# A change to a kernel

A Trainium2 kernel in Tile. Each change is traced through the code before it is run; then its result is given, and at the end why.

## The inputs

From the reference program:

~~~python
D_MODEL = 2048
BATCH = 1
SEQ = 256
DEPTH = 2
N_MIXERS = 2
N_ATTN_LAYERS = (DEPTH + N_MIXERS - 1) // N_MIXERS
N_RNN_LAYERS = DEPTH // N_MIXERS
GRID_W = 64
ROPE_THETA = 10000.0
HEAD_DIM = 128
N_Q_HEADS = D_MODEL // HEAD_DIM
N_KV_HEADS = 4
GQA_GROUP = N_Q_HEADS // N_KV_HEADS
Q_BLOCK = 128
ROPE_AXIS_DIM = HEAD_DIM // 2
ROPE_FREQS = ROPE_AXIS_DIM // 2
QKV_DIM = (N_Q_HEADS + 2 * N_KV_HEADS) * HEAD_DIM
D_RNN = D_MODEL
RNN_BLOCK_W = 256
RNN_BLOCKS = D_RNN // RNN_BLOCK_W
CONV_W = 4
CONV_LEFT = 2
CONV_RIGHT = CONV_W - 1 - CONV_LEFT
LRU_C = 8.0
D_FF = -(-8 * D_MODEL // (3 * 256)) * 256
EPS = 1e-6
kernel_name = "hybrid_axial_gqa_rglru_encoder"
_drawn_inputs = setup_inputs
def setup_inputs(seed: int = 0) -> dict:
    key = jax.random.key(seed)
    ks = jax.random.split(key, 24)
    f32 = jnp.float32
    def nrm(k, shape, fan_in):
        return jax.random.normal(k, shape, f32) * (fan_in ** -0.5)
    def small(k, shape, scale=0.01):
        return jax.random.normal(k, shape, f32) * scale
    u = jax.random.uniform(ks[15], (N_RNN_LAYERS, 2, D_RNN), f32, minval=0.9, maxval=0.999)
    s_lam = u ** (1.0 / LRU_C)
    rnn_lambda = jnp.log(s_lam) - jnp.log1p(-s_lam)
    return {
        "x": jax.random.normal(ks[0], (BATCH, SEQ, D_MODEL), f32),
        "norm_mix": 1.0 + small(ks[1], (DEPTH, D_MODEL), 0.02),
        "norm_ffn": 1.0 + small(ks[2], (DEPTH, D_MODEL), 0.02),
        "attn_w_qkv": nrm(ks[3], (N_ATTN_LAYERS, D_MODEL, QKV_DIM), D_MODEL),
        "attn_q_gain": 1.0 + small(ks[4], (N_ATTN_LAYERS, HEAD_DIM), 0.02),
        "attn_k_gain": 1.0 + small(ks[5], (N_ATTN_LAYERS, HEAD_DIM), 0.02),
        "attn_w_o": nrm(ks[6], (N_ATTN_LAYERS, N_Q_HEADS * HEAD_DIM, D_MODEL), N_Q_HEADS * HEAD_DIM),
        "rnn_w_in": nrm(ks[7], (N_RNN_LAYERS, D_MODEL, 2 * D_RNN), D_MODEL),
        "rnn_conv_w": nrm(ks[8], (N_RNN_LAYERS, CONV_W, D_RNN), CONV_W),
        "rnn_conv_b": small(ks[9], (N_RNN_LAYERS, D_RNN)),
        "rnn_w_a": nrm(ks[10], (N_RNN_LAYERS, 2, RNN_BLOCKS, RNN_BLOCK_W, RNN_BLOCK_W), RNN_BLOCK_W),
        "rnn_b_a": small(ks[11], (N_RNN_LAYERS, 2, D_RNN)),
        "rnn_w_i": nrm(ks[12], (N_RNN_LAYERS, 2, RNN_BLOCKS, RNN_BLOCK_W, RNN_BLOCK_W), RNN_BLOCK_W),
        "rnn_b_i": small(ks[13], (N_RNN_LAYERS, 2, D_RNN)),
        "rnn_lambda": rnn_lambda,
        "rnn_w_out": nrm(ks[14], (N_RNN_LAYERS, D_RNN, D_MODEL), D_RNN),
        "ffn_w_gate": nrm(ks[16], (DEPTH, D_MODEL, D_FF), D_MODEL),
        "ffn_w_up": nrm(ks[17], (DEPTH, D_MODEL, D_FF), D_MODEL),
        "ffn_w_down": nrm(ks[18], (DEPTH, D_FF, D_MODEL), D_FF),
    }
def setup_inputs(seed=0):
    import zlib
    import numpy as np
    out = dict(_drawn_inputs(seed))
    spreads = {}
    factors = {'norm_mix': 3.765,
     'norm_ffn': 2.669,
     'attn_q_gain': 8.0,
     'attn_k_gain': 8.0,
     'rnn_b_a': 44.938,
     'rnn_b_i': 32.626,
     'rnn_conv_b': 3.228}
    for name, (base, spread) in spreads.items():
        noise = np.random.default_rng([zlib.crc32(name.encode()), seed]).standard_normal(out[name].shape)
        drawn = base * np.exp(spread * noise) if base else spread * noise
        out[name] = __import__('jax').numpy.asarray(drawn.astype(out[name].dtype))
    for name, factor in factors.items():
        out[name] = (out[name] * factor).astype(out[name].dtype)
    return out
~~~

## The kernel

This version passes the check below.

~~~python
from contextlib import ExitStack
from functools import partial
import numpy as np
import concourse.bacc as bacc
import concourse.bass as bass
import concourse.tile as tile
from concourse import mybir
from concourse._compat import with_exitstack
from concourse.bass_utils import run_bass_kernel_spmd
F32 = mybir.dt.float32
F32R = mybir.dt.float32r
AF = mybir.ActivationFunctionType
ALU = mybir.AluOpType
AX = mybir.AxisListType
P = 128
S = 256
D = 2048
KT = D // P
NQ = 16
NKV = 4
GROUP = NQ // NKV
NBLK = 8
DFF = 5632
PARTS = [8, 8, 8, 8, 12]
UNIT = 4
SEVEN = (0, 1, 2, 4, 5, 6)
FEWER = {0: (0, 5, 6), 1: (4, 5, 6), 2: (1, 4, 5, 6)}
HALF = 8
CHUNK = HALF * P
WIDE = 512
RING = 5
MORE = 2
RAWS = 3
SCRATCH = 8192
NW = D // WIDE
COMMON = {"ssq", "nm", "nr", "rsq_s"}
EPS = 1e-6
LRU_C = 8.0
GRID_W = 64
WARM = 10
FIRST = 41
ONES = 2
NORM = 9
SPREAD = 26
ROTATE = (6, 10, 14, 18)
KEYS = (46, 49, 52, 55)
USUAL = (17, 22, 18, 9, 9)
EARLY = (32, 31, 30, 28, 26, 24)
LATE = ((10, 23, 15, 13, 9), (5, 18, 17, 9, 5))
GATE_BUFS = 4
FRONT = 5
WHEN = (18, 25, 32, 39, 42, 46, 50, 54, 58, 60, 62, 64, 66, 70, 74)
WHEN_FIRST = (37, 40, 44, 48, 51, 54, 58, 61, 63, 65, 67, 69, 71, 75, 79)
WHEN_LAST = (5, 9, 13, 17, 19, 20, 21, 24, 24, 25, 26, 27, 33, 39, 39)
PK = {}
_o = 0
for _n, _w in (
    ("norm_mix", 32), ("gains", 2), ("norm_ffn", 32), ("conv_w", 64), ("conv_b", 16),
    ("b_a", 32), ("b_i", 32), ("lam", 32),
):
    PK[_n] = _o
    _o += _w
PKW = _o
PK0 = 34
AXES = [64 * a + 32 * h + f for h in range(2) for a in range(2) for f in range(32)]
@with_exitstack
def trunk(ctx, tc, w, out):
    nc = tc.nc
    act, dve, pool, pe, sync = nc.scalar, nc.vector, nc.gpsimd, nc.tensor, nc.sync
    cst = ctx.enter_context(tc.tile_pool(name="cst", bufs=1))
    wp = ctx.enter_context(tc.tile_pool(name="wp", bufs=3))
    xp = ctx.enter_context(tc.tile_pool(name="xp", bufs=16))
    tp = ctx.enter_context(tc.tile_pool(name="tp", bufs=2))
    scope = [tp]
    ps_a = ctx.enter_context(tc.tile_pool(name="ps_a", bufs=4, space=bass.MemoryType.PSUM))
    ps_m = ctx.enter_context(tc.tile_pool(name="ps_m", bufs=4, space=bass.MemoryType.PSUM))
    uid = [0]
    def nm(s):
        uid[0] += 1
        return f"{s}_{uid[0]}"
    def tmp(tag, shape=(P, S), dt=F32, bufs=2):
        pl = tp if tag in COMMON else scope[-1]
        return pl.tile(list(shape), dt, tag=tag, name=nm(tag), bufs=bufs)
    newest = {}
    def follow(i, j):
        tc.add_manual_dep(
            i.ins, j.ins.name,
            mybir.DependencyInfo(mybir.DependencyClass.NoSync, mybir.DependencyReason.DATA),
            reason="order",
        )
    ring, held, ft, ahead, tail, parted = [0], [], [], [], [], []
    def parts(shape):
        n = ring[0] = (ring[0] + 1) % (RING + MORE)
        if ft and n >= RING:
            return [scope[-1].tile(shape, F32R, tag="x" + t, name=nm(t), bufs=MORE) for t in ("hi", "lo")]
        return [wp.tile(shape, F32R, tag=t, name=nm(t), bufs=RING) for t in ("hi", "lo")]
    used = [0]
    def landing(shape):
        n = used[0] = (used[0] + 1) % (RING + RAWS)
        if ft and n >= RING:
            return scope[-1].tile(shape, F32, tag="xraw", name=nm("raw"), bufs=RAWS)
        return wp.tile(shape, F32, tag="raw", name=nm("raw"), bufs=RING)
    def behind(key, i):
        if key in newest:
            follow(i, newest[key])
        newest[key] = i
        for rule in [rule for rule in ahead if key == rule[2]]:
            rule[0] -= 1
            if rule[0] == 0:
                follow(i, rule[1])
                ahead.remove(rule)
    def load_half(src, pieces=1, then=None, transfers=1):
        raw = landing([P, CHUNK])
        hi, lo = parts([P, CHUNK])
        n = src.shape[1]
        for i in range(0, n, n // transfers):
            to = raw.rearrange("p (a b) -> p a b", a=n)[:, i : i + n // transfers, :]
            newest["load"] = sync.dma_start(out=to, in_=src[:, i : i + n // transfers, :])
        for i in range(pieces):
            sl = slice(i * CHUNK // pieces, (i + 1) * CHUNK // pieces)
            if i == pieces - 1 and then:
                then()
            behind("cast", act.copy(hi[:, sl], raw[:, sl]))
            behind("rest", dve.tensor_tensor(lo[:, sl], raw[:, sl], hi[:, sl].bitcast(F32), ALU.subtract))
        for rule in held:
            rule[0] -= 1
            if rule[0] < 0:
                follow(newest[rule[1]], rule[2])
        return hi, lo
    def load_seven(srcs, soon):
        raw = [landing([P, 2, WIDE]) for _ in range(2)]
        for r, src in zip(raw, srcs):
            sync.dma_start(out=r, in_=src)
        (b11, b21), (t1, b22) = ([r[:, j, :] for j in range(2)] for r in raw)
        got = {}
        def two(src, names):
            hi, lo = parts([P, 2, WIDE])
            behind("cast", act.copy(hi, src))
            behind("rest", dve.tensor_tensor(lo, src, hi[:].bitcast(F32), ALU.subtract))
            for j, name in enumerate(names):
                got[name] = hi[:, j, :], lo[:, j, :]
        def combine(o, x, y, op, hi, lo):
            behind("rest", dve.tensor_tensor(o, x, y, op))
            behind("cast", act.copy(hi, o))
            return lambda: behind("rest", dve.tensor_tensor(lo, o, hi.bitcast(F32), ALU.subtract))
        if soon:
            behind("rest", dve.tensor_tensor(t1, b11, t1, ALU.add))
        else:
            pool.dma_start(out=t1, in_=b11, accum_op=ALU.add)
        two(raw[0], ("b11", "b21"))
        two(raw[1], ("t1", "b22"))
        if tail:
            tail.pop(0)()
        one = [tmp(t, (P, WIDE), F32R) for t in ("ohi", "olo")]
        hi, lo = parts([P, 2, WIDE])
        got["t2"] = tuple(one)
        got["t3"], got["t4"] = ((hi[:, j, :], lo[:, j, :]) for j in range(2))
        t2 = b22
        rests = [
            combine(t2, t1, b22, ALU.add, *got["t2"]),
            combine(b11, t2, b11, ALU.subtract, *got["t3"]),
            combine(b21, t2, b21, ALU.add, *got["t4"]),
        ]
        while parted:
            follow(parted.pop(), newest["cast"])
        for rest in rests:
            rest()
        return got
    def halves(src):
        return [src[:, a : a + HALF, :] for a in range(0, KT, HALF)]
    def pairs(src):
        return [src[c] for c in range(src.shape[0])]
    def out_order(src, late=1):
        groups = [pairs(src[g]) for g in range(NW)]
        return sum([g[:-late] for g in groups[:2]] + [g[-late:] for g in groups[:2]] + groups[2:], [])
    def ffn_plan():
        at = np.cumsum([0] + PARTS) // UNIT
        plan = [("unit", i) for i in range(at[1])]
        for p in range(len(PARTS) - 1):
            for n, i in enumerate(range(at[p + 1], at[p + 2])):
                plan.append(("unit", i))
                plan += [("down", (p, g)) for g in range(2 * n, min(2 * n + 2, NW))]
        return plan
    def ffn_order(l):
        seq = []
        for what, i in ffn_plan():
            if what == "down":
                seq += pairs(w[f"w_down{l}_{i[0]}"][i[1]])
                continue
            both = [(w[f"w_gate{l}"][i, c], w[f"w_up{l}"][i, c]) for c in range(KT // 2)]
            seq += sum(([b] if c in (FEWER.get(i, SEVEN)) else list(b) for c, b in enumerate(both)), [])
        return seq + out_order(w[f"w_down{l}_{len(PARTS) - 1}"], UNIT // 2)
    order = [w["w_k"][i] for i in range(2 * KT // 4)]
    order += pairs(w["w_v"][0]) + sum((halves(w["w_q"][h]) for h in range(NQ)), [])
    order += out_order(w["w_o"]) + ffn_order(0)
    for b in range(-1, NBLK):
        xin = range(2 * b + 2, 2 * b + 4) if b + 1 < NBLK else []
        yin = range(KT + 2 * b, KT + 2 * b + 2) if b >= 0 else []
        both = [halves(w["w_in"][c]) for c in (*xin, *yin)]
        order += sum(zip(*both), ()) if b < 0 else sum(both, [])
    order += out_order(w["w_out"]) + ffn_order(1)
    taken, stock = [0], []
    def half():
        return stock.pop(0) if stock else bring()
    def bring():
        n = taken[0]
        taken[0] += 1
        if n == 0:
            return load_half(order[n], 2, first_x, 2)
        if n < KT // 2 and n % 2 == 0:
            load_x(2 * n, 4)
        if n == KT // 2 - 2:
            load_tables()
        got = load_seven(order[n], all(isinstance(o, bass.AP) for o in order[n - 3 : n])) if isinstance(order[n], tuple) else load_half(order[n], 2 if n == 1 else 1)
        g = n - KT // 2 - 1
        if 0 <= g < NW:
            sl = slice(g * WIDE, (g + 1) * WIDE)
            follow(sync.dma_start(out=x_tm[:, :, sl], in_=w["xt"][:, :, sl]), newest["load"])
        g -= 1
        if 0 < g <= NW:
            follow(newest["cast"], newest["square"])
        if 0 <= g < NW:
            token_squares(g)
        return got
    def narrow():
        hi, lo = half()
        return [(hi[:, i * P : (i + 1) * P], lo[:, i * P : (i + 1) * P]) for i in range(HALF)]
    clock = [0]
    waiting = []
    def later(delay, fn):
        waiting.append((clock[0] + delay, fn))
    def step():
        clock[0] += 1
        due = [i for i, (t, _) in enumerate(waiting) if t <= clock[0]]
        if due:
            waiting.pop(due[0])[1]()
    def flush():
        while waiting:
            waiting.pop(0)[1]()
    def new_acc():
        return ps_a.tile([P, 2 * S], F32, tag="acc", name=nm("acc"))
    TURNED = ((0, 0), (0, 1), (1, 1), (1, 0))
    def blocks(acc, wt, xs, k0, total=KT):
        for i in range(0, len(wt), 2):
            last = k0 + i + 2 == total
            for n, (j, part) in enumerate(TURNED):
                k, w, stop = k0 + i + j, wt[i + j][part], last and n == 3
                if part:
                    pe.matmul(acc[:, S:], w, xs[k][:, :S], start=False, stop=stop)
                else:
                    pe.matmul(acc, w, xs[k], start=(k == 0), stop=stop)
                if n % 2:
                    step()
    def project(xs):
        acc = new_acc()
        for k0 in range(0, len(xs), HALF):
            blocks(acc, narrow(), xs, k0, len(xs))
        return acc
    def three(o, hi, lo, x, start, stop):
        pe.matmul(o, hi, x[:, :S], start=start, stop=False)
        pe.matmul(o, hi, x[:, S:], start=False, stop=False)
        pe.matmul(o, lo, x[:, :S], start=False, stop=stop)
    def project_both(xs):
        banks = [new_acc() for _ in range(2)]
        for k0 in range(0, KT, HALF):
            wts = [narrow() for _ in banks]
            for i in range(0, HALF, HALF // 2):
                for bank, wt in zip(banks, wts):
                    blocks(bank, wt[i : i + HALF // 2], xs, k0 + i)
        return banks
    def block(xs, k, a):
        return tuple(xs[k][:, s + a * P : s + (a + 1) * P] for s in (0, S))
    def product(o, x, wt, start, stop):
        (xh, xl), (wh, wl) = x, wt
        pe.matmul(o, xh, wh, start=start, stop=False)
        pe.matmul(o, xl, wh, start=False, stop=False)
        step()
        pe.matmul(o, xh, wl, start=False, stop=stop)
        step()
    def wide(accs, xs, k0, total, fresh=None):
        hi, lo = half()
        fresh = fresh or (k0 == 0, k0 == 0)
        for n in range(4):
            j, a = (n % 2, n // 2) if k0 + 2 == total else (n // 2, n % 2)
            part = [t[:, j * WIDE : (j + 1) * WIDE] for t in (hi, lo)]
            product(accs[a], block(xs, k0 + j, a), part, j == 0 and fresh[a], k0 + j == total - 1)
    def wide_project(xs, total, bank=new_acc):
        accs = [bank() for _ in range(2)]
        for k0 in range(0, total, 2):
            wide(accs, xs, k0, total)
        return accs
    def add_residual(g, accs, norm, store=False, scale=None):
        for a in range(2):
            o = x_tm[:, a, g * WIDE : (g + 1) * WIDE]
            if scale is None:
                dve.tensor_tensor(o, o, accs[a], ALU.add)
            else:
                dve.scalar_tensor_tensor(o, accs[a], scale[:, a : a + 1], o, ALU.mult, ALU.add)
            if store:
                sync.dma_start(out=out[:, a, g * WIDE : (g + 1) * WIDE], in_=o)
        if norm is not None:
            norm.add(g)
    def groups(xs, total, ready, between, done):
        front = [[new_acc() for _ in range(2)] for _ in range(2)]
        for accs in front:
            for k0 in range(0, ready, 2):
                wide(accs, xs, k0, total)
        between()
        for g in range(NW):
            for k0 in range(ready, total, 2) if g < 2 else ():
                wide(front[g], xs, k0, total)
            done(g, front[g] if g < 2 else wide_project(xs, total))
    def output(xs, norm, close):
        def between():
            flush()
            close()
        groups(xs, KT, KT - 2, between, partial(add_residual, norm=norm))
    def evac(acc, tag):
        t = tmp(tag, bufs=4)
        act.copy(t, acc[:, S:])
        dve.tensor_tensor(t, acc[:, :S], t, ALU.add)
        return t
    def split(dst, src, eng=dve):
        (eng.copy if eng is act else eng.tensor_copy)(dst[:, :S], src)
        newest["split"] = dve.tensor_tensor(dst[:, S:], src, dst[:, :S].bitcast(F32), ALU.subtract)
    x_tm = cst.tile([P, 2, D], F32, tag="x", name="x")
    ident = cst.tile([P, P], F32, tag="ident", name="ident")
    pk = cst.tile([P, PKW], F32, tag="pk", name="pk")
    at = ctx.enter_context(ExitStack())
    ap = at.enter_context(tc.tile_pool(name="ap", bufs=2))
    scope.append(ap)
    xq = [ap.tile([P, 4, S], F32, tag=f"xq{k}", name=f"xq{k}", bufs=1) for k in range(KT // 4)]
    cn = ap.tile([P, 2 * S], F32, tag="cn", name="cn", bufs=1)
    ones = cst.tile([P, P], F32, tag="ones", name="ones")
    act.dma_start(out=pk[:, :PK0], in_=w["pk"][:, :PK0])
    pool.memset(ones, 1.0)
    idle = ps_m.tile([P, P], F32, tag="pm", name=nm("pm"))
    for i in range(WARM):
        pe.matmul(idle, ones, ones, start=True, stop=True)
    rope_c, rope_s = cn[:, :S], cn[:, S:]
    def col(name, i):
        o = PK[name] + i
        return pk[:, o : o + 1]
    def turn_blocks(src, engines, own=None, spread=None):
        turned = tmp("one", (P, 2, WIDE), bufs=1)
        own = tmp("two", (P, 2, WIDE), bufs=1) if own is None else own
        dve.transpose(turned, src)
        t = own.rearrange("p a (b c) -> p (a b) c", c=S)
        def move(i):
            of = turned[32 * i : 32 * i + 32].rearrange("p a (k j c) -> p k a j c", k=4, j=4)
            for j in range(4):
                to = t[32 * j : 32 * j + 32].rearrange("p k (a i c) -> p k a i c", a=2, i=4)
                eng = engines[(4 * i + j) % len(engines)]
                m = (eng.copy if eng is act else eng.tensor_copy)(to[:, :, :, i, :], of[:, :, :, j, :])
                if spread is not None:
                    behind("cast", m)
        for i in range(4):
            move(i) if spread is None else spread.append(partial(move, i))
        return t
    class Norm:
        def __init__(self, gname, gofs):
            self.g = (gname, gofs)
            self.xs = []
            self.ss = tmp("ssq", (P, 2, NW))
            self.forms = {}
        def scale(self, src):
            k = len(self.xs)
            g = col(self.g[0], self.g[1] + k)
            t = xp.tile([P, 2 * S], F32R, tag="xg", name=nm("xg"), bufs=16)
            newest["xh"] = act.activation(t[:, :S], src, AF.Copy, scale=g)
            newest["xl"] = dve.scalar_tensor_tensor(
                t[:, S:], src, g, t[:, :S].bitcast(F32), ALU.mult, ALU.subtract
            )
            self.xs.append(t)
        def square(self, g, a):
            sq = tmp("nsq" if not ft else "form", (P, WIDE), bufs=1 if not ft else 2)
            o = x_tm[:, a, g * WIDE : (g + 1) * WIDE]
            return act.activation(sq, o, AF.Square, accum_out=self.ss[:, a, g : g + 1])
        def add(self, g):
            for a in range(2):
                self.square(g, a)
            if g == NW - 1:
                self.finish()
            self.turn(g, (act, pool) if g < NW - 1 else (dve, act, dve, pool))
            if g == NW - 1 and self.g[0] == "norm_mix":
                held.extend([[4, "cast", newest["xh"]], [4, "rest", newest["xl"]]])
        def turn(self, g, engines):
            t = turn_blocks(x_tm[:, :, g * WIDE : (g + 1) * WIDE], engines)
            for k in range(4):
                self.scale(t[:, k, :])
            for i in range(2):
                if self.g[0] == "norm_ffn" and 2 * g + i in SEVEN:
                    self.form(2 * g + i, t[:, 2 * i : 2 * i + 2, :])
        def form(self, c, src):
            v, t = (tmp("form", (P, 2 * S)).rearrange("p (a b) -> p a b", a=n) for n in (2, 4))
            for j in range(2):
                act.activation(v[:, j, :], src[:, j, :], AF.Copy, scale=col(self.g[0], self.g[1] + 2 * c + j))
            (a11, a21), (a12, a22) = ([v[:, j, a * P : (a + 1) * P] for a in range(2)] for j in range(2))
            for i, x, y, op in (
                (0, a21, a22, ALU.subtract), (1, a11, a21, ALU.subtract),
                (2, t[:, 0, :], a11, ALU.subtract), (3, a12, t[:, 2, :], ALU.add),
            ):
                pool.tensor_tensor(t[:, i, :], x, y, op)
            hi, lo = (tmp(f"f{n}", (P, 4, P), F32R, bufs=len(SEVEN)) for n in "hl")
            act.copy(hi, t)
            dve.tensor_tensor(lo, t, hi[:].bitcast(F32), ALU.subtract)
            self.forms[c] = [(hi[:, i, :], lo[:, i, :]) for i in range(4)]
        def mean(self):
            ms = tmp("nm", (P, 2))
            dve.tensor_reduce(ms, self.ss, AX.X, ALU.add)
            return ms
        def finish(self):
            ms = self.mean()
            dve.tensor_scalar(ms, ms, 1.0 / D, EPS, ALU.mult, ALU.add)
            self.r = rsqrt(ms, "nr")
        def spread(self):
            dg, pst = tmp("dg", bufs=1), ps_m.tile([P, 2 * S], F32, tag="pm", name=nm("pm"))
            for a in range(2):
                sl = slice(a * P, a * P + P)
                dve.tensor_scalar(dg[:, sl], ident, self.r[:, a : a + 1], None, ALU.mult)
                pe.matmul(pst[:, sl], ones, dg[:, sl], start=True, stop=True)
            self.row = tmp("row", bufs=1)
            act.copy(self.row, pst[:, :S])
    def rsqrt(v, tag):
        shape = v.shape
        r = tmp(tag, shape)
        t = tmp("rsq_t" if shape[1] == S else "rsq_s", shape)
        table_act(t, v, AF.Ln)
        table_act(r, t, AF.Exp, scale=-0.5)
        dve.tensor_tensor(t, v, r, ALU.mult)
        dve.scalar_tensor_tensor(t, t, -0.5, r, ALU.mult, ALU.mult)
        dve.scalar_tensor_tensor(r, t, 1.5, r, ALU.add, ALU.mult)
        return r
    prev = [None]
    def table_op(i):
        if prev[0] is not None:
            follow(i, prev[0])
        prev[0] = i
    def table_act(*a, **k):
        table_op(act.activation(*a, **k))
    def ln_exp_tables():
        table_op(act.preload_act_table_set("natural_log_exp_and_others"))
    sync.dma_start(out=xq[0][:, :2, :], in_=w["x"][:, :2, :])
    ln_exp_tables()
    n0 = Norm("norm_mix", 0)
    def load_x(k0, n):
        a = k0 % 4
        sync.dma_start(out=xq[k0 // 4][:, a : a + n, :], in_=w["x"][:, k0 : k0 + n, :])
        for k in range(k0, k0 + n):
            n0.scale(xq[k // 4][:, k % 4, :])
    def first_x():
        for k in range(2):
            n0.scale(xq[0][:, k, :])
        follow(newest["xh"], newest["cast"])
        load_x(2, 2)
    eb = ap.tile([P, S], F32, tag="eb", name="eb", bufs=1)
    ebt = ap.tile([P, 2], F32, tag="ebt", name="ebt", bufs=1)
    gq = ap.tile([P, 1], F32, tag="gq", name="gq", bufs=1)
    rope = []
    r_t = []
    def token_squares(g):
        for a in range(2):
            newest["square"] = n0.square(g, a)
            follow(newest["square"], newest["cast"])
    def load_tables():
        sync.dma_start(out=cn, in_=w["cn"][:, : 2 * S])
        sync.dma_start(out=ident, in_=w["cn"][:, 2 * S :])
        dve.tensor_scalar(gq, col("gains", 0), float(P) ** -0.5, None, ALU.mult)
        tabs = [ap.tile([P, S], F32, tag=f"rope{k}", name=f"rope{k}", bufs=1) for k in range(2)]
        for t, src in zip(tabs, (rope_c, rope_s)):
            act.activation(t, src, AF.Copy, scale=gq)
        for src in (rope_c, rope_s):
            act.activation(src, src, AF.Copy, scale=col("gains", 1))
        rope.extend([tabs, (rope_c, rope_s)])
    def first_rms():
        ms = n0.mean()
        dve.tensor_scalar(ebt, ms, EPS / D, EPS * EPS, ALU.mult, ALU.add)
        dg = eb
        for a in range(2):
            dve.tensor_scalar(dg[:, a * P : (a + 1) * P], ident, ebt[:, a : a + 1], None, ALU.mult)
        dve.tensor_scalar(ms, ms, 1.0 / D, EPS, ALU.mult, ALU.add)
        r_t.append(rsqrt(ms, "rt0"))
        keys_values()
        def over_tokens():
            pst = ps_m.tile([P, 2 * S], F32, tag="pm", name=nm("pm"))
            for a in range(2):
                sl = slice(a * P, a * P + P)
                pe.matmul(pst[:, sl], ones, dg[:, sl], start=True, stop=True)
            act.copy(eb, pst[:, :S])
        later(ONES, over_tokens)
    k_acc = [new_acc() for _ in range(NKV)]
    for i in range(2 * KT // 4):
        wt = narrow()
        for k in (0, 2):
            for j in range(2):
                blocks(k_acc[2 * (i % 2) + j], wt[4 * j + k : 4 * j + k + 2], n0.xs, 4 * (i // 2) + k)
    later(FIRST, first_rms)
    def rope_sum(y, tabs, dst, eng=pool):
        c, s = tabs
        b = tmp("hb")
        for i in range(2):
            j = 1 - i
            eng.tensor_tensor(b[64 * j : 64 * j + 64], y[64 * i : 64 * i + 64], s[64 * i : 64 * i + 64], ALU.mult)
        eng.tensor_tensor(dst, y, c, ALU.mult)
        eng.tensor_tensor(dst, dst, b, ALU.add)
    def key(h, acc):
        y = evac(acc, "hy")
        sq = tmp("hsq" if h < 2 else "hq")
        pair = tmp("pr", (P, 2, S)) if h % 2 == 0 else None
        kf.extend([pair[:, i, :] for i in range(2)] if pair is not None else [])
        def rotate():
            act.activation(sq, y, AF.Square)
            rope_sum(y, rope[1], kf[h], dve)
        def stage():
            pst = ps_m.tile([P, 2 * S], F32, tag="pm", name=nm("pm"))
            pe.matmul(pst[:, :S], ones, sq, start=True, stop=True)
            v = tmp("fg")
            dve.scalar_tensor_tensor(v, pst[:, :S], 1.0 / P, eb, ALU.mult, ALU.add)
            dve.tensor_tensor(kf[h], kf[h], rsqrt(v, "fu"), ALU.mult)
            split(kT[h], kf[h])
        later(ROTATE[h], rotate)
        later(KEYS[h], stage)
    kf = []
    kT, vt, v_all = [], [], []
    def keys_values():
        kv = [ap.tile([P, 2, 2 * S], F32R, tag=f"xq{k}", name=f"kv{k}", bufs=1) for k in range(KT // 4)]
        kT.extend(kv[h // 2][:, h % 2, :] for h in range(NKV))
        v_all.extend(t.rearrange("p h (a b d) -> p a b h d", a=2, b=2) for t in kv[2:])
        vt.extend(v_all[h // 2][:, :, :, h % 2, :] for h in range(NKV))
    for h in range(NKV):
        key(h, k_acc[h])
    for a, acc in enumerate(wide_project(n0.xs, KT)):
        r = r_t[0][:, a : a + 1]
        for src, v in zip(acc.rearrange("p (t h d) -> t p h d", t=2, h=2), v_all):
            act.activation(v[:, 0, a], src, AF.Copy, scale=r)
            dve.scalar_tensor_tensor(v[:, 1, a], src, r, v[:, 0, a].bitcast(F32), ALU.mult, ALU.subtract)
    sync.dma_start(out=pk[:, PK0:], in_=w["pk"][:, PK0:])
    def attend(h, acc, dst):
        late = h >= NQ - 1
        eng = dve if late else pool
        d_sum, d_sc, d_turn, d_val, d_split = LATE[h - NQ] if h >= NQ - 2 else USUAL
        if h < len(EARLY):
            d_sc = EARLY[h]
        g = h // GROUP
        y = evac(acc, "hy")
        q = tmp("hq")
        rope_sum(y, rope[0], q, eng)
        qs = tmp("qs", (P, 2 * S), F32R)
        ms = tmp("ms", (P, 2))
        factor = []
        def sums():
            yt = ps_m.tile([P, 2, P], F32, tag="pm", name=nm("pm"))
            for a in range(2):
                pe.transpose(yt[:, a, :], y[:, a * P : (a + 1) * P], ident)
            for a in range(2):
                act.activation(yt[:, a, :], yt[:, a, :], AF.Square, accum_out=ms[:, a : a + 1])
            v = tmp("hv2", (P, 2))
            dve.scalar_tensor_tensor(v, ms, 1.0 / P, ebt, ALU.mult, ALU.add)
            factor.append(rsqrt(v, "hf2"))
        def scores():
            sc = ps_m.tile([P, 2, S], F32, tag="pm", name=nm("pm"))
            for a in range(2):
                three(sc[:, a, :], qs[:, a * P : (a + 1) * P], qs[:, S + a * P : S + (a + 1) * P], kT[g], True, True)
            f = factor.pop()
            mx = tmp("mx", (P, 2))
            dve.tensor_reduce(mx, sc, AX.X, ALU.max, negate=True)
            ahead.append([4, dve.tensor_tensor(mx, mx, f, ALU.mult), "rest"])
            pr = tmp("pr", (P, 2, S))
            sm = tmp("sm", (P, 2))
            for a in range(2):
                o = slice(a, a + 1)
                table_act(pr[:, a, :], sc[:, a, :], AF.Exp, bias=mx[:, o], scale=f[:, o], accum_out=sm[:, o])
            rs = tmp("rs", (P, 2))
            ahead.append([5, dve.reciprocal(rs, sm), "rest"])
            for a in range(2):
                divided = act.activation(pr[:, a, :], pr[:, a, :], AF.Copy, scale=rs[:, a : a + 1])
            ahead.append([5, divided, "cast"])
            def turn():
                pt = ps_m.tile([P, 2, S], F32, tag="pm", name=nm("pm"))
                for b in range(2):
                    for a in range(2):
                        pe.transpose(pt[:, b, a * P : (a + 1) * P], pr[:, a, b * P : (b + 1) * P], ident)
                pT = tmp("pT", (P, 2, 2 * S), F32R)
                ahead.append([4, act.copy(pT[:, :, :S], pt), "cast"])
                rest = dve.tensor_tensor(pT[:, :, S:], pt, pT[:, :, :S].bitcast(F32), ALU.subtract)
                ahead.append([4, rest, "rest"])
                def values():
                    po = ps_m.tile([P, 2 * S], F32, tag="pm", name=nm("pm"))
                    for b in range(2):
                        three(po[:, :S], vt[g][:, 0, b, :], vt[g][:, 1, b, :], pT[:, b, :], b == 0, b == 1)
                    split(dst, po[:, :S], act)
                later(d_val, values)
            later(d_turn, turn)
        later(d_split, partial(split, qs, q))
        later(d_sum, sums)
        later(d_sc, scores)
    def act_four():
        return xp.tile([P, UNIT, 2 * S], F32R, tag="act", name=nm("act"), bufs=4)
    def act_tiles(n):
        return [t[:, i, :] for t in [act_four() for _ in range(n // UNIT)] for i in range(UNIT)]
    o_t = act_tiles(NQ)
    for h in range(NQ):
        attend(h, project(n0.xs), o_t[h])
    cs = cst.tile([P, 32], F32, tag="cs", name="cs")
    ncs = cst.tile([P, 32], F32, tag="ncs", name="ncs")
    def decay_constants():
        lam = pk[:, PK["lam"] : PK["lam"] + 32]
        e, s, s2, q = (tmp(f"lr{i}", (P, 32), bufs=1) for i in range(4))
        dve.tensor_scalar(s, lam, -1.0, None, ALU.mult)
        dve.tensor_tensor(e, lam, s, ALU.max)
        table_act(e, e, AF.Exp, scale=-1.0)
        dve.tensor_scalar(s2, e, 2.0, None, ALU.add)
        dve.reciprocal(s2, s2)
        dve.tensor_tensor(e, e, s2, ALU.mult)
        dve.tensor_tensor(s2, e, e, ALU.mult)
        dve.tensor_scalar(q, s2, 2.0 / 15.0, 2.0 / 13.0, ALU.mult, ALU.add)
        for d in (11, 9, 7, 5, 3, 1):
            dve.tensor_tensor(q, q, s2, ALU.mult)
            dve.tensor_scalar(q, q, 2.0 / d, None, ALU.add)
        dve.tensor_tensor(q, q, e, ALU.mult)
        dve.scalar_tensor_tensor(q, s, 0.0, q, ALU.max, ALU.add)
        dve.tensor_scalar(cs, q, LRU_C, None, ALU.mult)
        dve.tensor_scalar(ncs, q, -LRU_C, None, ALU.mult)
    def begin_ffn():
        scope.pop()
        ft.append(ExitStack())
        scope.append(ft[0].enter_context(tc.tile_pool(name="fp", bufs=2)))
    def end_attention():
        decay_constants()
        at.close()
        begin_ffn()
    nf = Norm("norm_ffn", 0)
    output(o_t, nf, end_attention)
    def ffn(norm, nxt):
        def bank():
            return ps_m.tile([P, 2 * S], F32, tag="pm", name=nm("pm"))
        def unit(seven, beside, engines, soon, early):
            xs, r = norm.xs, [norm.r[:, a : a + 1] for a in range(2)]
            m1, p5, p6, p7 = (bank() for _ in range(4))
            c11, c21, c12, c22 = (new_acc() for _ in range(4))
            new = [m1, p5, p7, p6, c11, c21, c12, c22]
            def fresh(o):
                n = len(new)
                new[:] = [b for b in new if b is not o]
                return len(new) < n
            one, h = (tmp(n, (P, 2, WIDE), bufs=1) for n in ("one", "two"))
            (base, u), (v, x) = ([t[:, a, :] for a in range(2)] for t in (one, h))
            def sums():
                follow(act.copy(base, m1), newest["cast"])
                first = dve.tensor_tensor(u, base, p6, ALU.add)
                if early:
                    follow(first, newest["rest"])
                dve.tensor_tensor(v, u, p5, ALU.subtract)
                dve.tensor_tensor(u, u, p7, ALU.add)
                ahead.append([2, dve.tensor_tensor(x, u, p5, ALU.subtract), "rest"])
            for c in range(KT // 2):
                if c not in seven:
                    for pair in ((c11, c21), (c12, c22)):
                        wide(pair, xs, 2 * c, KT, [fresh(o) for o in pair])
                        if tail and pair[0] is c11 and (c > seven[-1] or tail[0] in wholes):
                            tail.pop(0)()
                        if pair[0] is c11 and c == seven[-1] + 1:
                            stock.extend([bring() for _ in range(3 if early else 0)])
                            sums()
                    continue
                wt, end = half(), c == seven[-1]
                n1, n3, n2, n4 = norm.forms[c]
                a11, a12, a22 = block(xs, 2 * c, 0), block(xs, 2 * c + 1, 0), block(xs, 2 * c + 1, 1)
                for o, y, b in (
                    (m1, a11, "b11"), (c11, a12, "b21"), (p5, n1, "t1"), (c12, n4, "b22"),
                    (p6, n2, "t2"), (p7, n3, "t3"), (c21, a22, "t4"),
                ):
                    product(o, y, wt[b], fresh(o), end and any(o is m for m in (m1, p5, p7, p6)))
            for o, y, b in ((base, base, c11), (u, u, c21)):
                features = dve.tensor_tensor(o, y, b, ALU.add)
            for a, (o, y, b) in enumerate(((base, v, c12), (u, x, c22))):
                table_act(o, o, AF.Silu, scale=r[a])
                last = dve.tensor_tensor(y, b, y, ALU.subtract)
            dve.tensor_tensor(h, h, one, ALU.mult)
            ahead.extend([[1 if soon else 3, features, "rest"], [2 if soon else 4, last, "rest"]])
            t, ht = act_four(), turn_blocks(h, engines, h, tail if beside else None)
            def whole():
                act.copy(t[:, :, :S], ht)
                dve.tensor_tensor(t[:, :, S:], ht, t[:, :, :S].bitcast(F32), ALU.subtract)
            if beside:
                wholes.append(whole)
                tail.append(whole)
            else:
                whole()
            return [t[:, k, :] for k in range(UNIT)]
        wholes = []
        hid = [[] for _ in PARTS]
        ends = np.cumsum(PARTS) // UNIT
        for what, i in ffn_plan():
            if what == "unit":
                hid[int(np.searchsorted(ends, i, "right"))] += unit(FEWER.get(i, SEVEN), i < ends[-1] - 1, (act,) if i < ends[-1] - 1 else (act, dve), i == 0, 0 < i < ends[0])
            else:
                while any(t in wholes[: ends[i[0]]] for t in tail):
                    tail.pop(0)()
                for a, acc in enumerate(wide_project(hid[i[0]], PARTS[i[0]], bank)):
                    t = tmp("form", (P, WIDE))
                    m = act.activation(t, acc, AF.Copy, scale=norm.r[:, a : a + 1])
                    if i[1] % 2:
                        parted.append(m)
                    pool.dma_start(out=x_tm[:, a, i[1] * WIDE : (i[1] + 1) * WIDE], in_=t, accum_op=ALU.add)
        if nxt is not None:
            ln_exp_tables()
        groups(hid[-1], PARTS[-1], PARTS[-1] - UNIT, lambda: None, partial(add_residual, norm=nxt, store=nxt is None, scale=norm.r))
        scope.pop()
        ft.pop().close()
    nr = Norm("norm_mix", KT)
    ffn(nf, nr)
    rt = ctx.enter_context(ExitStack())
    scope.append(rt.enter_context(tc.tile_pool(name="rp", bufs=2)))
    later(SPREAD, nr.spread)
    def conv_branch(ct, bank, first=False):
        t, run = evac(bank, "ev"), bank[:, S:]
        b = tmp("cb", (P, S + 4))
        pool.memset(b[:, 0:2], 0.0)
        pool.memset(b[:, S + 2 : S + 4], 0.0)
        dve.tensor_tensor(b[:, 2 : S + 2], t, nr.row, ALU.mult)
        xc = tmp("xc", bufs=4)
        tap = act.activation(run, b[:, 0:S], AF.Identity, bias=col("conv_b", ct), scale=col("conv_w", ct))
        for k in range(1, 4):
            o = xc if k == 3 else run
            dve.scalar_tensor_tensor(o, b[:, k : k + S], col("conv_w", KT * k + ct), run, ALU.mult, ALU.add)
        xs = tmp("xs", (P, 2 * S), F32R, bufs=4)
        split(xs, xc)
        if first:
            ahead.extend([[FRONT, tap, "cast"], [FRONT, newest["split"], "rest"]])
        return xc, xs
    def gelu_branch(ct):
        bank = project(nr.xs)
        y = tmp("gl") if ct >= KT - 2 else bank[:, S:]
        dve.tensor_tensor(y, evac(bank, "ev"), nr.row, ALU.mult)
        return y
    gate_w = {}
    def load_gates(n, queue=sync):
        if n >= 4 * NBLK:
            return
        b, g = divmod(n, 4)
        lo = tmp("glo", (P, 4, P), F32R, bufs=GATE_BUFS)
        hi = tmp("ghi", (P, 4, P), F32R, bufs=GATE_BUFS)
        raw = tmp("graw", (P, 4, P), bufs=GATE_BUFS)
        queue.dma_start(out=raw, in_=w["w_gates"][b, :, 4 * g : 4 * g + 4, :])
        pool.tensor_copy(hi, raw)
        pool.tensor_tensor(lo, raw, hi[:].bitcast(F32), ALU.subtract)
        gate_w[n] = hi, lo
    class Block:
        def __init__(self, b):
            self.b = b
            self.eng = pool if b < NBLK - 1 else dve
            self.xcs, self.ys = [], []
            self.gate, self.th, self.hs = {}, {}, {}
        def gelu(self):
            for y in self.ys:
                table_act(y, y, AF.Gelu_apprx_tanh)
        def gates(self, g):
            b = self.b
            hi, lo = gate_w.pop(4 * b + g)
            pst = ps_m.tile([P, 2 * S], F32, tag="pm", name=nm("pm"))
            for j in range(2):
                o = pst[:, j * S : (j + 1) * S]
                for k in range(2):
                    m = 2 * k + j
                    x = self.xcs[k][1]
                    three(o, hi[:, m, :], lo[:, m, :], x, k == 0, k == 1)
            load_gates(4 * b + g + GATE_BUFS)
            for j in range(2):
                bias = col("b_a" if g < 2 else "b_i", (g % 2) * KT + 2 * b + j)
                sg = tmp(f"sg{g}")
                table_act(sg, pst[:, j * S : (j + 1) * S], AF.Sigmoid, bias=bias)
                if g >= 2:
                    pool.tensor_tensor(sg, sg, self.xcs[j][0], ALU.mult)
                else:
                    self.th[g, j] = pst[:, j * S : (j + 1) * S]
                    c = g * KT + 2 * b + j
                    table_act(self.th[g, j], sg, AF.Tanh, scale=cs[:, c : c + 1])
                self.gate[g, j] = sg
        def decay(self, d, j):
            a, th, c = self.gate[d, j], self.th[d, j], d * KT + 2 * self.b + j
            table_act(a, a, AF.Exp, scale=ncs[:, c : c + 1])
            q = tmp("sq", bufs=4)
            act.activation(q, a, AF.Square)
            dve.scalar_tensor_tensor(th, q, 1.0, th, ALU.add, ALU.mult)
        def scan(self, d, j):
            a, th = self.gate[d, j], self.th[d, j]
            table_act(th, th, AF.Sqrt)
            dve.tensor_tensor(th, th, self.gate[2 + d, j], ALU.mult)
            h = tmp("h", bufs=4)
            if d == 0:
                dve.tensor_tensor_scan(h, a, th, 0.0, ALU.mult, ALU.add)
            else:
                dve.tensor_tensor_scan(h[:, ::-1], a[:, ::-1], th[:, ::-1], 0.0, ALU.mult, ALU.add)
                self.eng.tensor_tensor(self.hs[j], self.hs[j], h, ALU.add)
            self.hs.setdefault(j, h)
        def finish(self, j):
            y = self.ys[j]
            dve.tensor_tensor(y, self.hs[j], y, ALU.mult)
            split(g_t[2 * self.b + j], y)
    g_t = act_tiles(KT)
    units = [(d, j) for j in range(2) for d in range(2)]
    blk = nxt = None
    for b in range(-1, NBLK):
        blk, nxt = nxt, Block(b + 1) if b + 1 < NBLK else None
        if b > 0:
            held.clear()
        if blk:
            work = [partial(blk.gates, g) for g in range(4)]
            work += [partial(blk.decay, *u) for u in units]
            work += [partial(blk.scan, *u) for u in units]
            work += [blk.gelu] + [partial(blk.finish, j) for j in range(2)]
            when = WHEN_LAST if not nxt else WHEN if b else WHEN_FIRST
            for t, fn in zip(when, work):
                later(t, fn)
        if nxt:
            banks = [] if blk else project_both(nr.xs)
            nxt.xcs = [conv_branch(2 * b + 2 + i, banks[i] if banks else project(nr.xs), not blk) for i in range(2)]
            if not blk:
                for g in range(GATE_BUFS):
                    load_gates(g, pool)
        if blk:
            blk.ys = [gelu_branch(2 * b + i) for i in range(2)]
    def end_recurrence():
        ln_exp_tables()
        rt.close()
        begin_ffn()
    nf = Norm("norm_ffn", KT)
    output(g_t, nf, end_recurrence)
    ffn(nf, None)
def _tiles(a):
    k, n = a.shape
    return np.ascontiguousarray(a.reshape(k // P, P, n // P, P).transpose(2, 1, 0, 3))
def _wide(a):
    k, n = a.shape
    return np.ascontiguousarray(a.reshape(k // (2 * P), 2, P, n // WIDE, WIDE).transpose(3, 0, 2, 1, 4))
def _feat(a):
    return a.reshape(-1, P).T
def _consts():
    f = np.float32
    nf = P // 4
    freqs = f(10000.0) ** (-np.arange(nf, dtype=f) / f(nf))
    p = np.array(AXES)
    t = np.arange(S)
    axis, half, fr = p // 64, (p % 64) // 32, freqs[p % 32]
    pos = np.where(axis[:, None] == 0, (t // GRID_W)[None, :], (t % GRID_W)[None, :]).astype(f)
    ang = pos * fr[:, None]
    sgn = np.where(half == 0, f(1.0), f(-1.0))[:, None]
    eye = np.eye(P, dtype=f)
    return np.ascontiguousarray(np.concatenate([np.cos(ang), np.sin(ang) * sgn, eye], 1).astype(f))
def kernel(**inp):
    inp = {k: np.asarray(v) for k, v in inp.items()}
    pk = np.concatenate(
        [
            _feat(inp["norm_mix"]), np.stack([inp["attn_q_gain"][0], inp["attn_k_gain"][0]], 1)[AXES],
            _feat(inp["norm_ffn"]), _feat(inp["rnn_conv_w"][0]),
            _feat(inp["rnn_conv_b"][0]), _feat(inp["rnn_b_a"][0]), _feat(inp["rnn_b_i"][0]),
            _feat(inp["rnn_lambda"][0]),
        ],
        1,
    )
    w_qkv = inp["attn_w_qkv"][0]
    heads = np.arange((NQ + NKV) * P).reshape(-1, P)[:, AXES].reshape(-1)
    w_qk, w_v = w_qkv[:, heads], w_qkv[:, (NQ + NKV) * P :]
    w_k = w_qk[:, NQ * P :].reshape(4, 4, P, 2, 2, P).transpose(0, 3, 2, 4, 1, 5)
    w_k = np.ascontiguousarray(w_k).reshape(8, P, HALF, P)
    arr = {
        "x": np.ascontiguousarray(inp["x"][0].reshape(S, KT, P).transpose(2, 1, 0)),
        "xt": np.ascontiguousarray(inp["x"][0].reshape(2, P, D).transpose(1, 0, 2)),
        "pk": np.ascontiguousarray(pk),
        "cn": _consts(),
        "w_q": _tiles(w_qk[:, : NQ * P]),
        "w_v": _wide(w_v),
        "w_k": w_k,
        "w_o": _wide(inp["attn_w_o"][0]),
        "w_in": _tiles(inp["rnn_w_in"][0]),
        "w_out": _wide(inp["rnn_w_out"][0]),
    }
    gates = np.concatenate([inp["rnn_w_a"][0], inp["rnn_w_i"][0]], 0)
    gates = gates.reshape(4, NBLK, 2, P, 2, P).transpose(1, 3, 0, 2, 4, 5)
    arr["w_gates"] = np.ascontiguousarray(gates).reshape(NBLK, P, 16, P)
    for l in range(2):
        for m in ("gate", "up"):
            arr[f"w_{m}{l}"] = _wide(inp[f"ffn_w_{m}"][l])
        r0 = 0
        for p, n in enumerate(PARTS):
            arr[f"w_down{l}_{p}"] = _wide(inp["ffn_w_down"][l][r0 * P : (r0 + n) * P])
            r0 += n
    nc = bacc.Bacc("TRN2", target_bir_lowering=False, num_devices=1, dynamic_dma_scratch_size=SCRATCH)
    w = {n: nc.dram_tensor(f"in_{n}_dram", a.shape, F32, kind="ExternalInput").ap() for n, a in arr.items()}
    out = nc.dram_tensor("out_0_dram", (P, 2, D), F32, kind="ExternalOutput").ap()
    with tile.TileContext(nc, schedule_with_timeline_sim=True) as tc:
        with tc.manual_schedule(engines={mybir.EngineType.PE}):
            trunk(tc, w, out)
    r = run_bass_kernel_spmd(nc, [{f"in_{n}_dram": a for n, a in arr.items()}], core_ids=[0])
    got = np.asarray(r.results[0]["out_0_dram"])
    return np.ascontiguousarray(got.transpose(1, 0, 2)).reshape(1, S, D)
~~~

## The check

Each version is built for the chip and then run in the instruction-level simulator with its race detector on. The run must end, and the outputs must be finite and agree with the reference within bounds. A version can fail by a data race, a semaphore race, a deadlock, NaN or inf, wrong values, a read of memory that it has not written, or a refusal by the build. The simulator fills memory that was never written with NaN and refuses most reads of bytes that still belong to an earlier tile. Tile gives a tile its slot at its first write; tiles of one tag take their slots in the order in which the code first writes them, while other ready work may be reordered; a deadlock over slots is found when the kernel is built.

## Change 1, to the kernel above

~~~diff
--- before.py
+++ after.py
@@ -346,7 +346,7 @@
         own = tmp("two", (P, 2, WIDE), bufs=1) if own is None else own
         dve.transpose(turned, src)
         t = own.rearrange("p a (b c) -> p (a b) c", c=S)
-        def move(i):
+        def move(i, strict=False):
             of = turned[32 * i : 32 * i + 32].rearrange("p a (k j c) -> p k a j c", k=4, j=4)
             for j in range(4):
                 to = t[32 * j : 32 * j + 32].rearrange("p k (a i c) -> p k a i c", a=2, i=4)
@@ -645,20 +645,25 @@
                 return len(new) < n
             one, h = (tmp(n, (P, 2, WIDE), bufs=1) for n in ("one", "two"))
             (base, u), (v, x) = ([t[:, a, :] for a in range(2)] for t in (one, h))
+            chain = []
+            def link(i):
+                if early:
+                    follow(i, chain[-1])
+                    chain.append(i)
+                return i
             def sums():
+                chain.append(newest["rest"])
                 follow(act.copy(base, m1), newest["cast"])
-                first = dve.tensor_tensor(u, base, p6, ALU.add)
-                if early:
-                    follow(first, newest["rest"])
-                dve.tensor_tensor(v, u, p5, ALU.subtract)
-                dve.tensor_tensor(u, u, p7, ALU.add)
-                ahead.append([2, dve.tensor_tensor(x, u, p5, ALU.subtract), "rest"])
+                link(dve.tensor_tensor(u, base, p6, ALU.add))
+                link(dve.tensor_tensor(v, u, p5, ALU.subtract))
+                link(dve.tensor_tensor(u, u, p7, ALU.add))
+                ahead.append([2, link(dve.tensor_tensor(x, u, p5, ALU.subtract)), "rest"])
             for c in range(KT // 2):
                 if c not in seven:
                     for pair in ((c11, c21), (c12, c22)):
                         wide(pair, xs, 2 * c, KT, [fresh(o) for o in pair])
-                        if tail and pair[0] is c11 and (c > seven[-1] or tail[0] in wholes):
-                            tail.pop(0)()
+                        if tail and pair[0] is c11 and c > seven[-1]:
+                            tail.pop(0)(early)
                         if pair[0] is c11 and c == seven[-1] + 1:
                             stock.extend([bring() for _ in range(3 if early else 0)])
                             sums()
@@ -672,31 +677,31 @@
                 ):
                     product(o, y, wt[b], fresh(o), end and any(o is m for m in (m1, p5, p7, p6)))
             for o, y, b in ((base, base, c11), (u, u, c21)):
-                features = dve.tensor_tensor(o, y, b, ALU.add)
+                features = link(dve.tensor_tensor(o, y, b, ALU.add))
             for a, (o, y, b) in enumerate(((base, v, c12), (u, x, c22))):
                 table_act(o, o, AF.Silu, scale=r[a])
-                last = dve.tensor_tensor(y, b, y, ALU.subtract)
+                last = link(dve.tensor_tensor(y, b, y, ALU.subtract))
             dve.tensor_tensor(h, h, one, ALU.mult)
             ahead.extend([[1 if soon else 3, features, "rest"], [2 if soon else 4, last, "rest"]])
             t, ht = act_four(), turn_blocks(h, engines, h, tail if beside else None)
-            def whole():
-                act.copy(t[:, :, :S], ht)
-                dve.tensor_tensor(t[:, :, S:], ht, t[:, :, :S].bitcast(F32), ALU.subtract)
+            def whole(move=list, strict=False):
+                move()
+                hi = act.copy(t[:, :, :S], ht)
+                lo = dve.tensor_tensor(t[:, :, S:], ht, t[:, :, :S].bitcast(F32), ALU.subtract)
+                if strict:
+                    behind("cast", hi)
+                    behind("rest", lo)
             if beside:
-                wholes.append(whole)
-                tail.append(whole)
+                tail.append(partial(whole, tail.pop()))
             else:
                 whole()
             return [t[:, k, :] for k in range(UNIT)]
-        wholes = []
         hid = [[] for _ in PARTS]
         ends = np.cumsum(PARTS) // UNIT
         for what, i in ffn_plan():
             if what == "unit":
-                hid[int(np.searchsorted(ends, i, "right"))] += unit(FEWER.get(i, SEVEN), i < ends[-1] - 1, (act,) if i < ends[-1] - 1 else (act, dve), i == 0, 0 < i < ends[0])
+                hid[int(np.searchsorted(ends, i, "right"))] += unit(FEWER.get(i, SEVEN), i < ends[-1] - 1, (act,) if i < ends[-1] - 1 else (act, dve), i < ends[0], 0 < i < ends[0])
             else:
-                while any(t in wholes[: ends[i[0]]] for t in tail):
-                    tail.pop(0)()
                 for a, acc in enumerate(wide_project(hid[i[0]], PARTS[i[0]], bank)):
                     t = tmp("form", (P, WIDE))
                     m = act.activation(t, acc, AF.Copy, scale=norm.r[:, a : a + 1])
~~~

### Trace

1. Hunks in order.
 - `move(i, strict=False)` gains an argument that its body does not use.
 - `unit` gains `chain` and `link`. `sums` and the later `features` and `last` lines go through `link`, on tags "one" and "two" and banks p5, p6, p7 and the four accumulators.
 - The pop in the whole-weight branch becomes `c > seven[-1]` with `(early)`.
 - `whole` now runs the last move first, and chains its copies if strict. `tail` gets four entries a unit instead of five.
 - `wholes` and the `while any(...)` drain before each down product are gone.
 - The `soon` argument becomes `i < ends[0]`.
 - No shape, tag or buffer count changes.

2. Are the callables well formed? `turn_blocks` appends `partial(move, 0..3)` when `tail` is passed. `tail.append(partial(whole, tail.pop()))` removes move 3 and appends whole(move 3), leaving [m0, m1, m2, whole]. The call in `load_seven`, `tail.pop(0)()`, gives `move(i)` or `whole(m3)`. The call `tail.pop(0)(early)` gives `move(i, early)` or `whole(m3, early)`. For unit 10, `beside` is false: `turn_blocks` runs its moves at once, and `whole()` uses `move=list`, so `move()` makes an empty list. No `wholes` reference remains.

3. Does the removed drain leave a down product reading an unwritten `act` tile? With PARTS [8,8,8,8,12] and UNIT 4, ends = [2,4,6,8,11]. The plan is units 0, 1, 2, down(0,0..1), 3, down(0,2..3), 4, down(1,0..1), and so on.
 - Unit 0: the tail is empty throughout; it ends with four entries.
 - Unit 1, seven (4,5,6): three `load_seven` calls pop m0, m1, m2. At c=7 the c11 pair pops whole 0 with `early` true. The tail is empty, then refilled.
 - Unit 2, seven (1,4,5,6): four `load_seven` calls pop m0, m1, m2 and whole 1. The two halves for c=0 come from `stock` and bring no `load_seven`.
 - Then down(0,0) reads t0 and t1, both written in code order before it.
 - Units 3 to 10, SEVEN: calls at c=0,1,2 pop the moves, and c=4 pops the whole of the previous unit. So down(1,0) after unit 4 has t2 (written in unit 3) and t3 (in unit 4). The last group reads t8, t9 (written in unit 10) and t10 (written directly).
 The tail is empty when the second layer starts. The drain had nothing left to do.

4. Could the prefetch shift a pop out of its unit? `stock` is filled only when `early`, that is in unit 1, with three brings: the up half of c=7 and the gate and up halves of unit 2's c=0. All three are plain halves, since 0 is not in FEWER[2]. No pop moves.

5. Slots of "one" and "two", one buffer each. The first writes run one0, turned0, one1, turned1. Unit 1's first write to "one" is `act.copy(base, m1)` in `sums`, which needs turned0 released after move 3. Its first write to "two" is `v`, which needs h0 released after whole 0. Both are popped at c=7 just before `sums()`. In units 2 to 10 every pop precedes c=7. No later reader of an old h remains behind a new first write.

6. Slots of "act", four. First writes follow unit order. Unit 4's whole, in unit 5, takes the slot of t0, whose last reader is down(0,3) after unit 3. Unit 10's takes that of t6, last read by down(3,3) after unit 9. Readers precede writers on the manually ordered PE.

7. Does the strict whole close a cycle? In unit 1 at c=7 the order of "cast" is: gate half, move 3's four copies, hi of whole 0, then the three stock casts. "rest" runs: gate half, lo of whole 0, then three stock rests. Beyond that order, whole 0 needs only unit 0's finished h, and a slot freed by products long issued. The third stock cast needs a pair of parts. Seven earlier parts in the ring lead back to c=5's third part, as c=6 took three, the gate half one and the stock three. That part's products precede on the PE and need neither `sums` nor whole 0. All casts and moves are on `act` (engines `(act,)` for i < 10), and all rests on `dve`, so each edge stays on one engine.

8. Does `link` close one? `chain.append(newest["rest"])` takes the third stock rest, the same predecessor that the old `follow(first, newest["rest"])` had. Then first, v, u, x, two features and two lasts run in code order. The lasts read c12, c22 and v or x, not the Silu results, so the Silu order adds nothing. c12 and c22 need the second c=7 pair, whose weights are in stock already and do not wait on the chain. `link` is never called before `sums`, so `chain[-1]` exists; with `early` false it only returns its argument.

9. The altered counts in `ahead`: unit 1 now uses 1 and 2 instead of 3 and 4. The next "rest" events come at unit 2's c=1, the first `load_seven`. Its three preceding orders are plain APs, so `soon` is true there, and the t1 add is event one: it follows `features`. The rest in the first `two` is event two: it follows x and `last`. Those need unit 1's products, earlier on the PE than c=1's, and the chain's predecessor, the third stock rest. Nothing in the chain waits for c=1's weights. The edges point forward in code.

10. The backward edge `follow(parted.pop(), newest["cast"])` deserves a look. After down(0,1), unit 3's c=0 call pops m0 of unit 2, and the down evacuation follows the t4 cast. m0 needs unit 2's transposed h, and the casts need parts freed by products already issued; none needs a "form" tile or a bank that the evacuation holds. Later downs repeat this with the next unit's m0. No loop forms.

11. Same-memory ordering and values: hi and lo read `ht` after move 3 in code, so Tile's tracked RAW edges add the semaphores. DVE's own RAW hazard, which the Trainium skill's VectorE page says draining does not cover, is served by those same edges; NoSync edges only order. The arithmetic is unchanged and no operand gains a new memory or dtype.

12. Weighing: no fault was found. The riskiest new access is the down product's read of t1, once guarded by the drain; unit 2's `load_seven` at c=6 pops whole 1 before down(0,0). The next risk is a cycle through the strict whole, closed because it needs unit 0's h and its new edges follow casts and rests that come before it. The forecast is a pass.

Verdict before the run: it passes the check (chance of passing: 90 in 100).

### Result

The version passed the check. It also gave the right result on a Trainium2 chip.

## Why change 1 passed

A near version deadlocked:

~~~text
DeadlockException: Deadlock detected!
Tile raw_874_4193 (needed by I-4195, InstDMACopy from kernel.py::133) is waiting for a slot of tag 'xraw' of pool 'fp' (bufs=3); all of that tag's slots are held by raw_842_4019, raw_845_4037, raw_848_4055.
Tile raw_864_4142 (needed by I-4144, InstDMACopy from kernel.py::133) is waiting for a slot of tag 'raw' of pool 'wp' (bufs=5); all of that tag's slots are held by raw_832_3968, raw_833_3969, raw_851_4073, raw_854_4091, raw_855_4092.
Tile two_753_3567 (needed by I-3907, InstTensorTensor from kernel.py::657) is waiting for a slot of tag 'two' of pool 'fp' (bufs=1); all of that tag's slots are held by two_681_3221.
[cut]
~~~

From that version to this one (the hunks that bear on the fault; 2 others are left out):

~~~diff
--- before.py
+++ after.py
@@ -662,6 +663,6 @@
                     for pair in ((c11, c21), (c12, c22)):
                         wide(pair, xs, 2 * c, KT, [fresh(o) for o in pair])
-                        if tail and pair[0] is c11 and (c > seven[-1] or tail[0] in wholes):
-                            tail.pop(0)()
+                        if tail and pair[0] is c11 and c > seven[-1]:
+                            tail.pop(0)(early)
                         if pair[0] is c11 and c == seven[-1] + 1:
                             stock.extend([bring() for _ in range(3 if early else 0)])
@@ -680,29 +681,26 @@
             for a, (o, y, b) in enumerate(((base, v, c12), (u, x, c22))):
                 table_act(o, o, AF.Silu, scale=r[a])
-                newest["end"] = last = link(dve.tensor_tensor(y, b, y, ALU.subtract))
+                last = link(dve.tensor_tensor(y, b, y, ALU.subtract))
             dve.tensor_tensor(h, h, one, ALU.mult)
-            counts = (1, 2) if soon else (2, 2) if early else (3, 4)
-            ahead.extend([n, i, "rest"] for n, i in zip(counts, (features, last)))
+            ahead.extend([[1 if soon else 3, features, "rest"], [2 if soon else 4, last, "rest"]])
             t, ht = act_four(), turn_blocks(h, engines, h, tail if beside else None)
-            def whole():
-                act.copy(t[:, :, :S], ht)
+            def whole(move=list, strict=False):
+                move()
+                hi = act.copy(t[:, :, :S], ht)
                 lo = dve.tensor_tensor(t[:, :, S:], ht, t[:, :, :S].bitcast(F32), ALU.subtract)
-                if beside:
-                    follow(lo, newest["end"])
+                if strict:
+                    behind("cast", hi)
+                    behind("rest", lo)
             if beside:
-                wholes.append(whole)
-                tail.append(whole)
+                tail.append(partial(whole, tail.pop()))
             else:
                 whole()
             return [t[:, k, :] for k in range(UNIT)]
-        wholes, chain = [], []
         hid = [[] for _ in PARTS]
         ends = np.cumsum(PARTS) // UNIT
         for what, i in ffn_plan():
             if what == "unit":
-                hid[int(np.searchsorted(ends, i, "right"))] += unit(FEWER.get(i, SEVEN), i < ends[-1] - 1, (act,) if i < ends[-1] - 1 else (act, dve), i == 0, 0 < i < ends[0])
+                hid[int(np.searchsorted(ends, i, "right"))] += unit(FEWER.get(i, SEVEN), i < ends[-1] - 1, (act,) if i < ends[-1] - 1 else (act, dve), i < ends[0], 0 < i < ends[0])
             else:
-                while any(t in wholes[: ends[i[0]]] for t in tail):
-                    tail.pop(0)()
                 for a, acc in enumerate(wide_project(hid[i[0]], PARTS[i[0]], bank)):
                     t = tmp("form", (P, WIDE))
~~~

The weakest place is the one buffer of tag "two". Unit 1's `v` is its next first write, so unit 0's `h` must first be read for the last time, by `whole`.

In the near version `tail` held five entries. Unit 1 has seven (4, 5, 6), so it popped four moves and left `whole` of unit 0 for c=0 of unit 2. By then `newest["end"]` was unit 1's `last`, so `follow(lo, newest["end"])` made `lo` wait for it. `last` needs `v`, `v` needs the slot of `h`, and `h` is held until `lo` has run: a cycle. The message's `two_753_3567`, waiting for the slot of `two_681_3221` from an InstTensorTensor, is that `v`: `v` is the only `tensor_tensor` that makes the first write of a "two" tile, and the 72 names from 681 to 753 are what the code takes from unit 0's `h` to unit 1's. The raw waits are likely the stalled loads behind it.

The original kernel also popped that `whole` in unit 2, but its `lo` carried no such edge and could run early.

Here `tail.append(partial(whole, tail.pop()))` leaves four entries. Unit 1 pops three moves in `load_seven`, then `tail.pop(0)(early)` at c=7 issues `whole` just before `sums()`, and `behind("rest", lo)` follows only an earlier rest. The deciding slot rule comes from the check's text and the message.

The trace in hindsight. Step 5 decided it: move 3 and whole 0 "popped at c=7 just before `sums()`", so both single slots are free before unit 1's next first writes. Step 7 closes the other half, the new edges on `hi` and `lo`. Step 3 has one false detail: "t8, t9 (written in unit 10)". By its own rule, unit 9's c=4 pops the whole of unit 8, so t8 is written in unit 9 and only t9 in unit 10; the conclusion stands. Step 6's "Readers precede writers on the manually ordered PE" is also inexact: only the readers are on the PE, while `whole` writes the "act" tiles on `act` and `dve`, which wait for the slot; its slot count stands. The counts of four tail entries, seven parts and the `ahead` events recount correctly. The pass settles the doubts of steps 9 and 10 about build-time cycles. The stated chip run shows a right result for this version; the near version gave no program.

To carry over. When deferred work that frees a single-buffer tag gets an ordering edge, find when each deferred call is popped for the unit with the fewest pops. Check that the edge's target, as bound at that pop, does not itself need the slot.
